# Feed-forward up-projection with a seven-product block scheme: preparation of the token-side factors and their slots in the block pools

A Trainium2 kernel in Tile, reviewed for correctness before it was run.

## The reference

~~~python
import jax, jax.numpy as jnp
from jax import lax
import numpy as np
D_MODEL = 1024
BATCH = 1
SEQ = 1024
DEPTH = 1
CONV_WIDTH = D_MODEL
CONV_K = 3
HEAD_DIM = 64
N_Q_HEADS = 8
N_KV_HEADS = 2
GQA_GROUP = N_Q_HEADS // N_KV_HEADS
WINDOW = 128
BLOCK = WINDOW
ROPE_THETA = 10000.0
Q_WIDTH = N_Q_HEADS * HEAD_DIM
KV_WIDTH = N_KV_HEADS * HEAD_DIM
D_FF = 2816
FFN_CONV_K = 3
EPS = 1e-5
IN_SIZES = (CONV_WIDTH, CONV_WIDTH, CONV_WIDTH, Q_WIDTH, KV_WIDTH, KV_WIDTH, D_MODEL, D_MODEL)
IN_WIDTH = sum(IN_SIZES)
IN_SPLITS = tuple(int(c) for c in np.cumsum(IN_SIZES)[:-1])
kernel_name = "hybrid_shortconv_swa_sinks_convffn"
def rmsnorm(x, w):
    xf = x.astype(jnp.float32)
    xf = xf * lax.rsqrt(jnp.mean(xf * xf, axis=-1, keepdims=True) + EPS)
    return xf.astype(x.dtype) * w
def causal_dwconv(v, w, b=None):
    k_taps = w.shape[0]
    s = v.shape[1]
    vp = jnp.pad(v, ((0, 0), (k_taps - 1, 0), (0, 0)))
    y = sum(w[i] * vp[:, i:i + s] for i in range(k_taps))
    if b is not None:
        y = y + b
    return y
def rope_tables(positions, dtype):
    inv_freq = ROPE_THETA ** (-jnp.arange(0, HEAD_DIM, 2, dtype=jnp.float32) / HEAD_DIM)
    ang = positions.astype(jnp.float32)[..., None] * inv_freq
    return jnp.cos(ang)[:, :, None, :].astype(dtype), jnp.sin(ang)[:, :, None, :].astype(dtype)
def apply_rope(x, cos, sin):
    x1, x2 = jnp.split(x, 2, axis=-1)
    return jnp.concatenate([x1 * cos - x2 * sin, x2 * cos + x1 * sin], axis=-1)
def sliding_window_attention(q, k, v, sinks):
    b, s = q.shape[:2]
    nb = s // BLOCK
    qb = q.reshape(b, nb, BLOCK, N_KV_HEADS, GQA_GROUP, HEAD_DIM)
    def with_prev(t):
        tb = t.reshape(b, nb, BLOCK, N_KV_HEADS, HEAD_DIM)
        prev = jnp.pad(tb[:, :-1], ((0, 0), (1, 0), (0, 0), (0, 0), (0, 0)))
        return jnp.concatenate([prev, tb], axis=2)
    kk, vv = with_prev(k), with_prev(v)
    scale = HEAD_DIM ** -0.5
    scores = jnp.einsum('bnqhgd,bnkhd->bnhgqk', qb, kk).astype(jnp.float32) * scale
    q_pos = jnp.arange(BLOCK)[:, None] + BLOCK
    k_pos = jnp.arange(2 * BLOCK)[None, :]
    rel = q_pos - k_pos
    band = (rel >= 0) & (rel < WINDOW)
    not_pad = (jnp.arange(nb)[:, None, None] > 0) | (k_pos[None] >= BLOCK)
    valid = band[None] & not_pad
    scores = jnp.where(valid[None, :, None, None], scores, -jnp.inf)
    sink = sinks.astype(jnp.float32).reshape(N_KV_HEADS, GQA_GROUP)[None, None, :, :, None, None]
    m = jnp.maximum(jnp.max(scores, axis=-1, keepdims=True), sink)
    p = jnp.exp(scores - m)
    denom = jnp.sum(p, axis=-1, keepdims=True) + jnp.exp(sink - m)
    probs = (p / denom).astype(v.dtype)
    out = jnp.einsum('bnhgqk,bnkhd->bnqhgd', probs, vv)
    return out.reshape(b, s, Q_WIDTH)
def setup_inputs(seed: int = 0) -> dict:
    key = jax.random.key(seed)
    ks = jax.random.split(key, 20)
    f32 = jnp.float32
    def nrm(k, shape, scale):
        return jax.random.normal(k, shape, f32) * scale
    x = jax.random.normal(ks[0], (BATCH, SEQ, D_MODEL), f32)
    positions = jnp.broadcast_to(jnp.arange(SEQ, dtype=jnp.int32), (BATCH, SEQ))
    return {
        "x": x,
        "positions": positions,
        "norm_mix_w": 1.0 + nrm(ks[1], (DEPTH, D_MODEL), 0.02),
        "w_in": nrm(ks[2], (DEPTH, D_MODEL, IN_WIDTH), D_MODEL ** -0.5),
        "b_in": nrm(ks[3], (DEPTH, IN_WIDTH), 0.02),
        "conv_mix_w": nrm(ks[4], (DEPTH, CONV_K, CONV_WIDTH), CONV_K ** -0.5),
        "w_conv_out": nrm(ks[5], (DEPTH, CONV_WIDTH, D_MODEL), CONV_WIDTH ** -0.5),
        "w_attn_out": nrm(ks[6], (DEPTH, Q_WIDTH, D_MODEL), Q_WIDTH ** -0.5),
        "b_attn_out": nrm(ks[7], (DEPTH, D_MODEL), 0.02),
        "sinks": nrm(ks[8], (DEPTH, N_Q_HEADS), 1.0),
        "w_mix_out": nrm(ks[9], (DEPTH, D_MODEL, D_MODEL), D_MODEL ** -0.5),
        "norm_ffn_w": 1.0 + nrm(ks[10], (DEPTH, D_MODEL), 0.02),
        "w_ffn_up": nrm(ks[11], (DEPTH, D_MODEL, 2 * D_FF), D_MODEL ** -0.5),
        "ffn_conv_w": nrm(ks[12], (DEPTH, FFN_CONV_K, D_FF), FFN_CONV_K ** -0.5),
        "ffn_conv_b": nrm(ks[13], (DEPTH, D_FF), 0.02),
        "w_ffn_down": nrm(ks[14], (DEPTH, D_FF, D_MODEL), D_FF ** -0.5),
        "norm_final_w": 1.0 + nrm(ks[15], (D_MODEL,), 0.02),
    }
def reference(x, positions, norm_mix_w, w_in, b_in, conv_mix_w, w_conv_out, w_attn_out,
              b_attn_out, sinks, w_mix_out, norm_ffn_w, w_ffn_up, ffn_conv_w, ffn_conv_b,
              w_ffn_down, norm_final_w):
    b, s, _ = x.shape
    cos, sin = rope_tables(positions, x.dtype)
    for l in range(DEPTH):
        u = rmsnorm(x, norm_mix_w[l])
        proj = u @ w_in[l] + b_in[l]
        cb, cc, cx, q, k, v, g_conv, g_attn = jnp.split(proj, IN_SPLITS, axis=-1)
        y_conv = (cb * causal_dwconv(cc * cx, conv_mix_w[l])) @ w_conv_out[l]
        q = apply_rope(q.reshape(b, s, N_Q_HEADS, HEAD_DIM), cos, sin)
        k = apply_rope(k.reshape(b, s, N_KV_HEADS, HEAD_DIM), cos, sin)
        v = v.reshape(b, s, N_KV_HEADS, HEAD_DIM)
        y_attn = sliding_window_attention(q, k, v, sinks[l]) @ w_attn_out[l] + b_attn_out[l]
        merged = jax.nn.sigmoid(g_conv) * y_conv + jax.nn.sigmoid(g_attn) * y_attn
        x = x + merged @ w_mix_out[l]
        u = rmsnorm(x, norm_ffn_w[l])
        up, gate = jnp.split(u @ w_ffn_up[l], 2, axis=-1)
        a = causal_dwconv(up, ffn_conv_w[l], ffn_conv_b[l])
        x = x + (jax.nn.silu(a) * gate) @ w_ffn_down[l]
    return rmsnorm(x, norm_final_w)
_drawn_inputs = setup_inputs
def setup_inputs(seed=0):
    import zlib
    import numpy as np
    out = dict(_drawn_inputs(seed))
    spreads = {}
    factors = {'norm_mix_w': 2.783,
     'b_attn_out': 44.096,
     'sinks': 64.0,
     'norm_ffn_w': 12.652,
     'ffn_conv_b': 17.574,
     'norm_final_w': 8.172,
     'b_in': 3.464}
    for name, (base, spread) in spreads.items():
        noise = np.random.default_rng([zlib.crc32(name.encode()), seed]).standard_normal(out[name].shape)
        drawn = base * np.exp(spread * noise) if base else spread * noise
        out[name] = __import__('jax').numpy.asarray(drawn.astype(out[name].dtype))
    for name, factor in factors.items():
        out[name] = (out[name] * factor).astype(out[name].dtype)
    return out
~~~

## The kernel before

This version deadlocked:

~~~text
DeadlockException: Deadlock detected!
Tile b22l_5631 (needed by I-5633, InstTensorTensor from kernel.py::104) is waiting for a slot of tag 'blk' of pool 'blka' (bufs=8); all of that tag's slots are held by b11h_5406, b11l_5407, b21h_5410, b21l_5411, b22h_5630, bt4h_5623, bt4l_5624, uf11_5404.
If the tiles on a line above must be live at the same time, raise bufs= for their tag or give some of them another tag.
  line 866, in kernel: with tile.TileContext(nc, schedule_with_timeline_sim=True) as tc:
~~~

~~~python
from contextlib import ExitStack
import numpy as np
import concourse.bass as bass
import concourse.tile as tile
from concourse import mybir
from concourse._compat import with_exitstack
F32 = mybir.dt.float32
F32R = mybir.dt.float32r
I32 = mybir.dt.int32
AF = mybir.ActivationFunctionType
ALU = mybir.AluOpType
P = 128
D = 1024
T = 1024
KC = D // P
NT = T // P
DFF = 2816
NF = DFF // P
NG = NF // 2
HD = 64
WIN = 128
EPS = 1e-5
N_ACT = 16
N_TMP = 2
N_WARM = (16, 2, 5)
SCALE = HD ** -0.5
MAGIC = 12582912.0
TWO_PI = 6.283185307179586
NEG = -3.0e38
COL_BIN = 0
COL_CW = COL_BIN + 46
COL_BAO = COL_CW + 24
COL_FW = COL_BAO + 8
COL_FB = COL_FW + 3 * NF
COL_SINK = COL_FB + NF
N_COL = COL_SINK + 8
CST_ID = 0
CST_FREQ = 128
CST_MASK = CST_FREQ + 32
N_CST = CST_MASK + 512
U_Q, U_K, U_V = 0, 4, 5
U_C, U_X, U_B = 6, 14, 22
U_GC, U_GA = 30, 38
def pieces_of_inv_two_pi(n):
    from fractions import Fraction
    rest = 1 / (2 * Fraction(314159265358979323846264338327950288419716939937510, 10 ** 50))
    out = []
    for _ in range(n):
        e = 0
        while rest * Fraction(2) ** e < 2 ** 11:
            e += 1
        k = int(rest * Fraction(2) ** e)
        out.append(float(Fraction(k) / Fraction(2) ** e))
        rest -= Fraction(k) / Fraction(2) ** e
    return out
@with_exitstack
def hybrid_kernel(ctx, tc, x, pos, cst, pcol, norms, w_in, w_ao, w_co, w_mix, w_up, w_down, out):
    nc = tc.nc
    const = ctx.enter_context(tc.tile_pool(name="const", bufs=1))
    small = ctx.enter_context(tc.tile_pool(name="small", bufs=3))
    actp = ctx.enter_context(tc.tile_pool(name="actp", bufs=N_ACT))
    tmpp = ctx.enter_context(tc.tile_pool(name="tmpp", bufs=N_TMP))
    rawp = ctx.enter_context(tc.tile_pool(name="rawp", bufs=2))
    psum = ctx.enter_context(tc.tile_pool(name="psum", bufs=4, space=bass.MemoryType.PSUM))
    dram = ctx.enter_context(tc.tile_pool(name="dram", bufs=1, space=bass.MemoryType.DRAM))
    midp = tc.alloc_tile_pool(name="midp", bufs=2)
    wp = tc.alloc_tile_pool(name="wp", bufs=3)
    big = tc.alloc_tile_pool(name="big", bufs=1, side="right")
    def act(name, dt=F32, shape=(P, T)):
        return actp.tile(list(shape), dt, name=name, tag="act")
    def tmp(name, dt=F32, shape=(P, T)):
        return tmpp.tile(list(shape), dt, name=name, tag="tmp")
    def mid(name, dt=F32, shape=(P, 4, T)):
        return midp.tile(list(shape), dt, name=name, tag="mid")
    def ps(name, shape=(P, T)):
        return psum.tile(list(shape), F32, name=name, tag="mm")
    cst_sb = const.tile([P, N_CST], F32, name="cst_sb")
    pcol_sb = const.tile([P, N_COL], F32, name="pcol_sb")
    ident = cst_sb[:, CST_ID:CST_ID + P]
    masks = [cst_sb[:, CST_MASK + 256 * i:CST_MASK + 256 * (i + 1)] for i in range(2)]
    eps = const.tile([P, 1], F32, name="eps")
    def pc(i):
        return pcol_sb[:, i:i + 1]
    def norm_weights(i):
        wb = act(f"nw{i}")
        tc.keep_in_program_order(nc.scalar.dma_start(wb, norms[i:i + 1, :].broadcast_to([P, D])))
        return wb
    def load_unit(src, name):
        raw = rawp.tile([P, 1024], F32, name=f"raw_{name}", tag="raw")
        nc.sync.dma_start(raw, src)
        return raw
    def split_unit(raw, name, spare=False, eng=None):
        if spare:
            hi, lo = act(f"wh_{name}", F32R), act(f"wl_{name}", F32R)
        else:
            hl = wp.tile([P, 2, 1024], F32R, name=f"w_{name}", tag="w")
            hi, lo = hl[:, 0], hl[:, 1]
        split(raw, hi, lo, eng)
        return hi, lo
    def unit(src, name, spare=False):
        return split_unit(load_unit(src, name), name, spare)
    def split(src, hi, lo, eng=None):
        first = nc.scalar.copy(hi, src)
        (eng or nc.vector).tensor_sub(lo, src, hi.bitcast(F32))
        return first
    def mm3(dst, ah, al, bh, bl, first, last):
        nc.tensor.matmul(dst, ah, bh, start=first, stop=False)
        nc.tensor.matmul(dst, ah, bl, start=False, stop=False)
        nc.tensor.matmul(dst, al, bh, start=False, stop=last)
    def rstd_of(sums, name):
        st = small.tile([P, 6], F32, name=f"st_{name}", tag="st")
        if len(sums) > 1:
            nc.vector.tensor_add(st[:, 0:1], sums[0], sums[1])
            sums = [st[:, 0:1]]
        nc.scalar.activation(st[:, 2:3], sums[0], AF.Sqrt, bias=eps, scale=1.0 / D)
        nc.vector.tensor_scalar(st[:, 1:2], sums[0], 1.0 / D, EPS, op0=ALU.mult, op1=ALU.add)
        nc.vector.reciprocal(st[:, 3:4], st[:, 2:3])
        nc.vector.scalar_tensor_tensor(st[:, 4:5], st[:, 3:4], st[:, 1:2], st[:, 3:4], op0=ALU.mult, op1=ALU.mult)
        nc.vector.tensor_scalar(st[:, 4:5], st[:, 4:5], -0.5, 1.5, op0=ALU.mult, op1=ALU.add)
        nc.vector.tensor_mul(st[:, 5:6], st[:, 3:4], st[:, 4:5])
        return st[:, 5:6]
    def square_sum(xt, junk, name):
        ss = small.tile([P, 1], F32, name=f"ss_{name}", tag="ss", bufs=4)
        nc.scalar.activation(junk, xt, AF.Square, accum_out=ss)
        return ss
    def norm_rows(xt, wb, name):
        y = act(f"y_{name}")
        r = rstd_of([square_sum(xt, y, name)], name)
        nc.vector.scalar_tensor_tensor(y, xt, r, wb, op0=ALU.mult, op1=ALU.mult)
        return y
    turned = {}
    def norm_cols(y, u, t, name, step=None):
        if step is not True:
            tp = turned[name] = ps(f"tp_{name}", (P, KC, P))
            for kc in range(KC):
                nc.tensor.transpose(tp[:, kc], y[:, kc * P:(kc + 1) * P], ident)
        if step is not False:
            cols = slice(t * P, (t + 1) * P)
            split(turned[name], u[:, 0, :, cols], u[:, 1, :, cols])
    def gemm_part(acc, w, u, cols, kcs=range(KC)):
        for kc in kcs:
            f = slice(kc * P, (kc + 1) * P)
            mm3(acc[:, cols], w[0][:, f], w[1][:, f], u[:, 0, kc, cols], u[:, 1, kc, cols], kc == 0, kc == KC - 1)
    halves = [slice(h * 512, (h + 1) * 512) for h in range(2)]
    def gemm_feat(w, u, name):
        acc = ps(f"ps_{name}")
        for cols in halves:
            gemm_part(acc, w, u, cols)
        return acc
    def rope_angles():
        v = nc.vector
        c = pieces_of_inv_two_pi(5)
        rt = mid("rt")
        cost, sint = [rt[:, i].rearrange("p (t a b f) -> p t a b f", t=NT, a=2, b=2) for i in range(2)]
        ang, rr, f, acc, a1, ri = [rt[:, 2 + i // 4, (i % 4) * 256:(i % 4 + 1) * 256].rearrange("p (t f) -> p t f", t=NT) for i in range(6)]
        a1r, ri, a2 = a1.bitcast(F32R), ri.bitcast(I32), ang
        yield v.tensor_copy(posf, posi)
        yield v.tensor_mul(ang, posf.unsqueeze(2).broadcast_to([P, NT, 32]),
                           cst_sb[:, CST_FREQ:CST_FREQ + 32].unsqueeze(1).broadcast_to([P, NT, 32]))
        yield v.tensor_copy(a1r, ang)
        yield v.tensor_sub(ang, ang, a1)
        yield v.tensor_scalar_mul(f, a1, c[0])
        yield v.tensor_copy(ri, f)
        yield v.tensor_copy(rr, ri)
        yield v.tensor_sub(acc, f, rr)
        v = nc.gpsimd
        for a, ci in ((a2, c[0]), (a1, c[1]), (a2, c[1]), (a1, c[2])):
            yield v.tensor_scalar_mul(f, a, ci)
            yield v.tensor_scalar_add(rr, f, MAGIC)
            yield v.tensor_scalar_sub(rr, rr, MAGIC)
            yield v.tensor_sub(f, f, rr)
            yield v.tensor_add(acc, acc, f)
        v = nc.vector
        for a, ci in ((a2, c[2]), (a1, c[3]), (a2, c[3]), (a1, c[4])):
            yield v.scalar_tensor_tensor(acc, a, ci, acc, op0=ALU.mult, op1=ALU.add)
        yield v.tensor_scalar_add(f, acc, MAGIC)
        yield v.tensor_scalar_sub(f, f, MAGIC)
        yield v.tensor_sub(ang, acc, f)
        yield v.tensor_scalar_add(acc, acc, 0.25)
        yield v.tensor_scalar_add(f, acc, MAGIC)
        yield v.tensor_scalar_sub(f, f, MAGIC)
        yield v.tensor_sub(rr, acc, f)
        for i in range(2):
            for dst, src, sign in ((cost, rr, 1), (sint, ang, 2 * i - 1)):
                nc.scalar.activation(dst[:, :, :, i], src.unsqueeze(2).broadcast_to([P, NT, 2, 32]), AF.Sin, scale=sign * TWO_PI)
        tables.extend([cost, sint])
    def turn_on(n=99):
        for _ in zip(range(n), angles):
            pass
    def rope_table(src, name):
        tp = ps(f"tp_{name}", (P, NT, P))
        for t in range(NT):
            nc.tensor.transpose(tp[:, t], src[:, t].rearrange("p a b f -> p (a b f)"), ident)
        dst = act(name)
        nc.scalar.copy(dst, tp.rearrange("p t q -> p (t q)"))
        return dst
    posi = const.tile([P, NT], I32, name="posi")
    warm = const.tile([P, 1], F32, name="warm")
    posf = const.tile([P, NT], F32, name="posf")
    u = big.tile([P, 2, KC, T], F32R, name="u1", tag="u")
    tables = []
    angles = rope_angles()
    xts, ys, early, ps_early = {}, {}, {}, {}
    zero = const.tile([P, 512], mybir.dt.bfloat16, name="zero")
    def keep_warm(n):
        z = ps("warm_up", (P, 512))
        for _ in range(n):
            nc.tensor.matmul(z, zero[:, :P], zero, start=True, stop=True)
    def load_x(t):
        xts[t] = act(f"x_{t}")
        nc.sync.dma_start(xts[t], x[t * P:(t + 1) * P, :])
    def rows_of(t):
        ys[t] = norm_rows(xts[t], wb, f"a{t}")
    def cols_of(t, step=None):
        norm_cols(ys[t], u, t, f"a{t}", step)
    def part(name, qt):
        if qt == 0:
            ps_early[name] = ps(f"ps_{name}")
        cols = slice(qt * 256, (qt + 1) * 256)
        for a, b in ((0, 0), (1, 0), (0, 1)):
            for kc in range(KC):
                f = slice(kc * P, (kc + 1) * P)
                nc.tensor.matmul(ps_early[name][:, cols], early[name][a][:, f], u[:, b, kc, cols],
                                 start=(a + b + kc) == 0, stop=b == 1 and kc == KC - 1)
    with tc.manual_schedule(engines={mybir.EngineType.PE, mybir.EngineType.Activation, mybir.EngineType.DVE, mybir.EngineType.SP, mybir.EngineType.Pool}):
        nc.vector.memset(eps, EPS)
        nc.scalar.activation(warm, eps, AF.Sqrt)
        nc.gpsimd.memset(zero, 0.0)
        keep_warm(N_WARM[0])
        load_x(0)
        nc.scalar.dma_start(posi, pos)
        nc.scalar.dma_start(cst_sb[:, CST_FREQ:CST_MASK], cst[:, CST_FREQ:CST_MASK])
        wb = act("nw0")
        nc.sync.dma_start(wb, norms[0:1, :].broadcast_to([P, D]))
        load_x(1)
        nc.sync.dma_start(cst_sb[:, :CST_FREQ], cst[:, :CST_FREQ])
        raw_k = load_unit(w_in[U_K], "k")
        load_x(2)
        load_x(3)
        raw_q0 = load_unit(w_in[U_Q], "q0")
        load_x(4)
        turn_on(2)
        rows_of(0)
        turn_on(1)
        rows_of(1)
        cols_of(0, False)
        keep_warm(N_WARM[1])
        cols_of(0, True)
        early["k"] = split_unit(raw_k, "k", eng=nc.gpsimd)
        turn_on(5)
        cols_of(1)
        keep_warm(N_WARM[2])
        raw_q1 = load_unit(w_in[U_Q + 1], "q1")
        load_x(5)
        load_x(6)
        load_x(7)
        nc.sync.dma_start(pcol_sb, pcol)
        nc.sync.dma_start(cst_sb[:, CST_MASK:], cst[:, CST_MASK:])
        rows_of(2)
        turn_on(20)
        early["q0"] = split_unit(raw_q0, "q0")
        rows_of(3)
        part("k", 0)
        cols_of(2)
        early["q1"] = split_unit(raw_q1, "q1")
        rows_of(4)
        part("q0", 0)
        cols_of(3)
        rows_of(5)
        part("q1", 0)
        part("k", 1)
        cols_of(4)
        rows_of(6)
        part("q0", 1)
        cols_of(5)
        rows_of(7)
        turn_on(4)
        part("q1", 1)
        part("k", 2)
        cols_of(6)
        turn_on(7)
        part("q0", 2)
        cols_of(7)
        turn_on()
        part("q1", 2)
        part("k", 3)
        table_cos = rope_table(tables[0], "cos")
        w_q2 = unit(w_in[U_Q + 2], "q2")
        part("q0", 3)
        table_sin = rope_table(tables[1], "sin")
        part("q1", 3)
    def rope_load(acc, col, name):
        r, sw = act(f"r_{name}"), act(f"sw_{name}")
        nc.scalar.activation(r, acc, AF.Identity, bias=pc(col))
        for b in range(4):
            o = b ^ 1
            nc.gpsimd.dma_start(sw[b * 32:(b + 1) * 32], r[o * 32:(o + 1) * 32])
        return r, sw, name
    def rope(part):
        r, sw, name = part
        q = tmp(f"q_{name}")
        nc.vector.tensor_mul(q, r, cos)
        nc.vector.tensor_mul(sw, sw, sin)
        nc.vector.tensor_add(q, q, sw)
        return q
    own = [slice(0, HD), slice(HD, P)]
    other = [own[1], own[0]]
    qs = [mid(f"qs{g}", F32R) for g in range(2)]
    ks = [act(f"ks{g}", F32R) for g in range(2)]
    kl = act("kl", F32R)
    def rope_keys(part):
        k = rope(part)
        for g in range(2):
            split(k[own[g]], ks[g][own[g]], kl[own[g]])
        for g in range(2):
            nc.vector.tensor_copy(ks[g][other[g]], ks[g][own[g]].bitcast(F32))
    def rope_queries(part, c):
        q = rope(part)
        for g in range(2):
            split(q[own[g]], qs[g][own[g], c], qs[g][other[g], c])
    turn = {"k": rope_load(ps_early["k"], COL_BIN + U_K, "k")}
    for i in range(2):
        turn[i] = rope_load(ps_early[f"q{i}"], COL_BIN + U_Q + i, f"q{i}")
    cos, sin = table_cos, table_sin
    ps_q2 = gemm_feat(w_q2, u, "q2")
    rope_keys(turn["k"])
    turn[2] = rope_load(ps_q2, COL_BIN + U_Q + 2, "q2")
    for i in range(2):
        rope_queries(turn[i], i)
    turn[3] = rope_load(gemm_feat(unit(w_in[U_Q + 3], "q3"), u, "q3"), COL_BIN + U_Q + 3, "q3")
    for i in range(2, 4):
        rope_queries(turn[i], i)
    pv = gemm_feat(unit(w_in[U_V], "v"), u, "v")
    vraw = act("vraw")
    nc.scalar.activation(vraw, pv, AF.Identity, bias=pc(COL_BIN + U_V))
    steps = [(n, g) for n in range(NT) for g in range(2)]
    fillers = [(U_GA + j, act) for j in range(8)] + [(U_C, tmp), (U_X, None)]
    filled = [None] * len(fillers)
    w_fill, ps_fill = {}, {}
    def fill_split(f, raw):
        w_fill[f] = split_unit(raw, f"fill{f}")
    def fill_part(f, h, kcs):
        if h == 0 and kcs[0] == 0:
            ps_fill[f] = ps(f"ps_fill{f}")
        gemm_part(ps_fill[f], w_fill[f], u, halves[h], kcs)
    def fill_evict(f):
        col, alloc = fillers[f]
        filled[f] = alloc(f"fill{f}")
        return nc.scalar.activation(filled[f], ps_fill[f], AF.Identity, bias=pc(COL_BIN + col))
    class Step:
        def __init__(self, i):
            self.n, self.g = steps[i]
            self.name = f"{self.n}{self.g}"
            self.queries = slice(self.n * P, (self.n + 1) * P)
        def scores(self):
            rows, g = own[self.g], self.g
            w0 = max(0, self.n - 1) * P
            kc = slice(w0, w0 + 256)
            self.s = ps(f"s{self.name}", (P, 4, 256))
            for c in range(4):
                nc.tensor.matmul(self.s[:, c], qs[g][:, c, self.queries], ks[g][:, kc], start=True, stop=False)
                nc.tensor.matmul(self.s[:, c], qs[g][rows, c, self.queries], kl[rows, kc], start=False, stop=True)
        def maxima(self):
            self.p = tmp(f"p{self.name}", F32, (P, 4, 256))
            self.st = st = small.tile([P, 5, 4], F32, name=f"sm{self.name}", tag="sm")
            for c in range(4):
                nc.vector.tensor_tensor_reduce(
                    out=self.p[:, c], in0=self.s[:, c], in1=masks[0 if self.n == 0 else 1], scale=SCALE,
                    scalar=pc(COL_SINK + 4 * self.g + c), op0=ALU.add, op1=ALU.max, accum_out=st[:, 0, c:c + 1])
            nc.vector.tensor_scalar_mul(st[:, 1], st[:, 0], -1.0)
            nc.vector.tensor_add(st[:, 3], st[:, 1], pcol_sb[:, COL_SINK + 4 * self.g:COL_SINK + 4 * self.g + 4])
        def exps(self):
            p, st = self.p, self.st
            for c in range(4):
                nc.scalar.activation(p[:, c], p[:, c], AF.Exp, bias=st[:, 1, c:c + 1], accum_out=st[:, 2, c:c + 1])
            nc.scalar.activation(st[:, 4], st[:, 3], AF.Exp)
        def norms(self):
            p, st = self.p, self.st
            nc.vector.tensor_add(st[:, 2], st[:, 2], st[:, 4])
            nc.vector.reciprocal(st[:, 3], st[:, 2])
            nc.vector.tensor_mul(p, p, st[:, 3].unsqueeze(2).broadcast_to([P, 4, 256]))
        def turn(self):
            self.pt = pt = ps(f"pt{self.name}", (P, 2, 4, P))
            for k2 in range(2):
                for c in range(4):
                    nc.tensor.transpose(pt[:, k2, c], self.p[:, c, k2 * P:(k2 + 1) * P], ident)
        def split(self):
            self.hl = [act(f"p{x}{self.name}", F32R, (P, 2, 4, P)) for x in "hl"]
            split(self.pt, *self.hl)
        def values(self):
            n0 = max(0, self.n - 1)
            self.o = ps(f"o{self.name}", (P, 4, P))
            for i in range(4):
                nc.tensor.matmul(self.o, vs[self.g][:, n0 + i // 2], self.hl[i % 2][:, i // 2], start=i == 0, stop=i == 3)
        def rest(self):
            self.os = act(f"os{self.name}", F32, (P, 4, P))
            r = other[self.g]
            return nc.scalar.copy(self.os[r], self.o[r])
        def total(self):
            r = own[self.g]
            nc.vector.tensor_add(self.os[r], self.o[r], self.os[other[self.g]])
        def store(self):
            r = own[self.g]
            return split(self.os[r], qs[0][r, :, self.queries], qs[1][r, :, self.queries])
    for f in range(2):
        fill_split(f, load_unit(w_in[U_GA + f], f"fill{f}"))
    fill_part(0, 0, range(KC))
    fill_part(0, 1, range(KC))
    tv = ps("tv", (P, NT, P))
    for t in range(NT):
        nc.tensor.transpose(tv[:, t], vraw[:, t * P:(t + 1) * P], ident)
    vs = [act(f"vs{g}", F32R, (P, NT, P)) for g in range(2)]
    for g in range(2):
        split(tv[:, :, own[g]], vs[g][:, :, own[g]], vs[g][:, :, other[g]])
    tc.keep_in_program_order(nc.scalar.activation(warm, eps, AF.Exp))
    raws = {}
    with tc.manual_schedule(engines={mybir.EngineType.PE, mybir.EngineType.Activation, mybir.EngineType.DVE}):
        st = [Step(i) for i in range(len(steps))]
        fill_part(1, 0, range(KC))
        st[0].scores()
        fill_evict(0)
        st[0].maxima()
        fill_part(1, 1, range(KC))
        st[0].exps()
        st[0].norms()
        fill_split(2, load_unit(w_in[U_GA + 2], "fill2"))
        for i, step in enumerate(st):
            nxt = st[i + 1] if i + 1 < len(st) else None
            prev = st[i - 1] if i else None
            f, h = 2 + i // 2, i % 2
            if h == 0 and f + 1 < len(fillers):
                raws[f + 1] = load_unit(w_in[fillers[f + 1][0]], f"fill{f + 1}")
            if nxt:
                nxt.scores()
            if h == 0:
                fill_evict(f - 1)
            if prev:
                prev.rest()
            step.turn()
            if nxt:
                nxt.maxima()
            if prev:
                prev.total()
            step.split()
            if nxt:
                nxt.exps()
            fill_part(f, h, range(KC))
            if nxt is st[-1]:
                nxt.norms()
            if prev:
                prev.store()
            if nxt and nxt is not st[-1]:
                nxt.norms()
            if f + 1 in raws and h == 1:
                fill_split(f + 1, raws[f + 1])
            if i == len(st) - 3:
                raw_ao = [load_unit(w_ao[q], f"ao{q}") for q in range(2)]
            if i == len(st) - 1:
                wa = [split_unit(raw_ao[0], "ao0")]
            step.values()
        st[-1].rest()
        st[-1].total()
        after_attention = st[-1].store().ins
        wa.append(split_unit(raw_ao[1], "ao1"))
    gas = filled[:8]
    def conv_c(i):
        c = tmp(f"c{i}")
        nc.scalar.activation(c, gemm_feat(unit(w_in[U_C + i], f"c{i}"), u, f"c{i}"), AF.Identity, bias=pc(COL_BIN + U_C + i))
        return c
    def conv_x(i, c, px=None):
        if px is None:
            px = gemm_feat(unit(w_in[U_X + i], f"x{i}"), u, f"x{i}")
        nc.vector.scalar_tensor_tensor(c, px, pc(COL_BIN + U_X + i), c, op0=ALU.add, op1=ALU.mult)
        t = tmp(f"cv{i}")
        nc.vector.tensor_scalar_mul(t, c, pc(COL_CW + 2 * 8 + i))
        nc.vector.scalar_tensor_tensor(t[:, 1:], c[:, :-1], pc(COL_CW + 8 + i), t[:, 1:], op0=ALU.mult, op1=ALU.add)
        nc.vector.scalar_tensor_tensor(t[:, 2:], c[:, :-2], pc(COL_CW + i), t[:, 2:], op0=ALU.mult, op1=ALU.add)
        return t
    def conv_b(i, t, z):
        pb = gemm_feat(unit(w_in[U_B + i], f"b{i}"), u, f"b{i}")
        nc.vector.scalar_tensor_tensor(t, pb, pc(COL_BIN + U_B + i), t, op0=ALU.add, op1=ALU.mult)
        split(t, z[:, i % 2, 0], z[:, i % 2, 1])
    t_0 = conv_x(0, filled[8], ps_fill[9])
    ms = gas
    for q in range(4):
        if q > 1:
            wa.append(unit(w_ao[q], f"ao{q}"))
        for jj in range(2):
            j = 2 * q + jj
            with tc.issue_after(after_attention):
                nc.scalar.activation(gas[j], gas[j], AF.Sigmoid)
            ya = ps(f"ya{j}")
            for cols in halves:
                for c in range(4):
                    f = slice((jj * 4 + c) * P, (jj * 4 + c + 1) * P)
                    mm3(ya[:, cols], wa[q][0][:, f], wa[q][1][:, f], qs[0][:, c, cols], qs[1][:, c, cols], c == 0, c == 3)
            nc.vector.scalar_tensor_tensor(ms[j], ya, pc(COL_BAO + j), gas[j], op0=ALU.add, op1=ALU.mult)
    ycs = [None] * 8
    zs = [None] * 4
    def conv_out(gr, hc):
        wc = unit(w_co[gr, hc], f"co{gr}{hc}")
        z = zs[gr]
        for jj in range(4):
            j = 4 * hc + jj
            yp = ps(f"yp{gr}{j}")
            for cols in halves:
                for k2 in range(2):
                    f = slice(k2 * 512 + jj * P, k2 * 512 + (jj + 1) * P)
                    mm3(yp[:, cols], wc[0][:, f], wc[1][:, f], z[:, k2, 0, cols], z[:, k2, 1, cols], k2 == 0, k2 == 1)
            if gr == 0:
                ycs[j] = act(f"yc{j}")
                nc.vector.tensor_copy(ycs[j], yp)
            else:
                nc.vector.tensor_add(ycs[j], yp, ycs[j])
    for gr in range(4):
        z = zs[gr] = mid(f"z{gr}", F32R, (P, 2, 2, T))
        if gr == 0:
            t = t_0
        else:
            c = conv_c(2 * gr)
            conv_out(gr - 1, 0)
            t = conv_x(2 * gr, c)
            conv_out(gr - 1, 1)
        conv_b(2 * gr, t, z)
        c = conv_c(2 * gr + 1)
        t = conv_x(2 * gr + 1, c)
        conv_b(2 * gr + 1, t, z)
    merged = []
    def gate_conv(j):
        gs = tmp(f"gc{j}")
        nc.scalar.activation(gs, gemm_feat(unit(w_in[U_GC + j], f"gc{j}"), u, f"gc{j}"), AF.Sigmoid, bias=pc(COL_BIN + U_GC + j))
        return gs
    def merge(j, gs):
        nc.vector.tensor_mul(gs, gs, ycs[j])
        nc.vector.tensor_add(gs, gs, ms[j])
        hi, lo = act(f"mh{j}", F32R), act(f"ml{j}", F32R)
        split(gs, hi, lo)
        merged.append((hi, lo))
    def token_tile(pairs, wts, t, name):
        yp = ps(f"{name}_{t}")
        tok = slice(t * P, (t + 1) * P)
        for hc in range(2):
            dst = yp[:, hc * 512:(hc + 1) * 512]
            for k, (hi, lo) in enumerate(pairs):
                wh, wl = wts[k // 2][hc]
                f = slice((k % 2) * 512, (k % 2 + 1) * 512)
                mm3(dst, hi[:, tok], lo[:, tok], wh[:, f], wl[:, f], k == 0, k == len(pairs) - 1)
        return yp
    def token_weights(w, gr, name, spare=False):
        return [unit(w[gr, hc], f"{name}{gr}{hc}", spare) for hc in range(2)]
    x1 = [None] * NT
    def add_first(t, yp):
        if t % 4 == 0:
            x1m = mid(f"x1_{t // 4}")
            for i in range(4):
                x1[t + i] = x1m[:, i]
        xr = tmp(f"xr{t}")
        tc.keep_in_program_order(nc.sync.dma_start(xr, x[t * P:(t + 1) * P, :]))
        nc.vector.tensor_add(x1[t], yp, xr)
    def add_next(t, yp):
        nc.vector.tensor_add(x1[t], yp, x1[t])
    def token_group(pairs, w, gr, name, add):
        wts = [token_weights(w, gr, name)]
        for t in range(NT):
            add(t, token_tile(pairs, wts, t, f"{name}p{gr}"))
    gs = gate_conv(0)
    conv_out(3, 0)
    gs1 = gate_conv(1)
    conv_out(3, 1)
    merge(0, gs)
    merge(1, gs1)
    for j in range(2, 4):
        merge(j, gate_conv(j))
    token_group(merged[0:2], w_mix, 0, "mx", add_first)
    for j in range(4, 6):
        merge(j, gate_conv(j))
    for j in range(6, 8):
        merge(j, gate_conv(j))
    tc.keep_in_program_order(nc.scalar.activation(warm, eps, AF.Sqrt))
    token_group(merged[2:4], w_mix, 1, "mx", add_next)
    wb = norm_weights(1)
    big.release()
    blka = tc.alloc_tile_pool(name="blka", bufs=8, side="right", reuse_waits="tile")
    xsp = dram.tile([NT, P, D], F32, name="xsp")
    hsp = dram.tile([NF, P, T], F32, name="hsp")
    def blk(pool, name, dt=F32R, shape=(P, 4, 512)):
        return pool.tile(list(shape), dt, name=name, tag="blk")
    uf = {}
    bs = {}
    def rows2(t):
        ys[t] = norm_rows(x1[t], wb, f"b{t}")
        nc.gpsimd.dma_start(xsp[t], x1[t])
    def cols2(t):
        th, cols = t // 4, slice(t % 4 * P, (t % 4 + 1) * P)
        tp = ps(f"tp_b{t}", (P, KC, P))
        for kc in range(KC):
            nc.tensor.transpose(tp[:, kc], ys[t][:, kc * P:(kc + 1) * P], ident)
        for kh in range(2):
            if (kh, th) not in uf:
                uf[kh, th] = blk(blka, f"uf{kh}{th}", F32)
            nc.scalar.copy(uf[kh, th][:, :, cols], tp[:, kh * 4:(kh + 1) * 4])
    def parts_of(pool, key, name):
        if key not in bs:
            bs[key] = blk(pool, f"b{name}h"), blk(pool, f"b{name}l")
        return bs[key]
    def block_parts(pool, key, src, cols, name):
        hi, lo = parts_of(pool, key, name)
        split(src, hi[:, :, cols], lo[:, :, cols])
    whole = slice(0, 512)
    wts = [token_weights(w_mix, 2, "mx", True), token_weights(w_mix, 3, "mx")]
    raws_up, parts_up, sums_up = {}, {}, {}
    where = {1: 0, 2: 1, 4: 2}
    def load_up(p):
        pools = (rawp, "raw") if p == 0 else (actp, "act")
        raws_up[p] = [pools[0].tile([P, 2, 512], F32, name=f"ru{p}{i}", tag=pools[1]) for i in range(2)]
        for i in range(2):
            nc.sync.dma_start(raws_up[p][i], w_up[p, i])
    def block_of(p, i):
        return raws_up[p][i // 2][:, i % 2]
    def sum_up(p, j, eng):
        if p not in sums_up:
            sums_up[p] = blk(blkb, f"su{p}", F32)
        st = sums_up[p]
        a, b = {1: (block_of(p, 3), block_of(p, 2)), 2: (st[:, 0], block_of(p, 0)),
                3: (block_of(p, 0), block_of(p, 3)), 4: (st[:, 1], block_of(p, 1))}[j]
        eng.tensor_add(st[:, j - 1], a, b)
    def prep_up(p, q, eng=None):
        eng = eng or nc.vector
        for j in {6: (1, 2), 7: (3,), 3: (4,)}.get(q, ()):
            sum_up(p, j, eng)
        src = block_of(p, where[q]) if q in where else sums_up[p][:, {5: 0, 6: 1, 7: 2, 3: 3}[q]]
        t = parts_up[p, q] = act(f"pu{p}{q}", F32R, (P, 2, 512))
        split(src, t[:, 0], t[:, 1])
    pz, pxy, tabs = {}, {}, {}
    factor = {1: "11", 2: "21", 3: "22", 4: "t4", 5: "t1", 6: "t2", 7: "t3"}
    def bank(p, q):
        if q in (1, 2, 6):
            if p not in pz:
                pz[p] = ps(f"pz{p}", (P, 2, 512))
            return pz[p][:, 0 if q < 6 else 1]
        if p not in pxy:
            pxy[p] = ps(f"pxy{p}", (P, 2, 512))
        return pxy[p][:, 0 if q in (7, 4) else 1]
    def product(p, q):
        dst, w, (bh, bl) = bank(p, q), parts_up[p, q], bs[factor[q]]
        more = q in (2, 4, 3)
        for kc in range(4):
            f = slice(kc * P, (kc + 1) * P)
            first, last = kc == 0 and not more, kc == 3
            for i, (a, b) in enumerate(((w[:, 0, f], bh), (w[:, 0, f], bl), (w[:, 1, f], bh))):
                nc.tensor.matmul(dst, a, b[:, kc], start=first and i == 0, stop=last and i == 2, skip_group_check=more)
    def after(p, q):
        v = nc.vector
        if q == 1:
            tabs[p] = act(f"uv{p}", F32, (P, 2, 512)), rawp.tile([P, T], F32, name=f"ga{p}", tag="raw"), tmp(f"gt{p}")
            nc.scalar.copy(tabs[p][0][:, 0], pz[p][:, 0])
            return
        uv, a, t = tabs[p]
        if q == 6:
            v.tensor_sub(uv[:, 0], pz[p][:, 1], uv[:, 0])
        elif q == 7:
            v.tensor_add(uv[:, 1], pxy[p][:, 0], uv[:, 0])
        elif q == 5:
            v.tensor_sub(a[:, 512:], uv[:, 1], pxy[p][:, 1])
        elif q == 4:
            v.tensor_add(a[:, :512], pxy[p][:, 0], uv[:, 0])
            nc.scalar.activation(t, a, AF.Identity, bias=pc(COL_FB + p), scale=pc(COL_FW + 2 * NF + p))
            v.scalar_tensor_tensor(t[:, 1:], a[:, :-1], pc(COL_FW + NF + p), t[:, 1:], op0=ALU.mult, op1=ALU.add)
            v.scalar_tensor_tensor(t[:, 2:], a[:, :-2], pc(COL_FW + p), t[:, 2:], op0=ALU.mult, op1=ALU.add)
            nc.scalar.activation(t, t, AF.Silu)
        elif q == 3:
            v.tensor_sub(uv[:, 0], pxy[p][:, 1], uv[:, 0])
            v.tensor_mul(t[:, :512], pz[p][:, 0], t[:, :512])
            v.tensor_mul(t[:, 512:], uv[:, 0], t[:, 512:])
            nc.gpsimd.dma_start(hsp[p], t)
    for t in range(NT):
        add_next(t, token_tile(merged[4:8], wts, t, "mxp2"))
        rows2(t)
        if t > 1:
            cols2(t - 2)
        if t == 4:
            load_up(0)
        if t == 6:
            for kh, key in ((0, "11"), (1, "21")):
                block_parts(blka, key, uf[kh, 0], whole, key)
            prep_up(0, 1)
            prep_up(0, 2)
    wp.release()
    midp.release()
    blkb = tc.alloc_tile_pool(name="blkb", bufs=7, reuse_waits="tile")
    tn = {}
    def token_sums(h, eng):
        c = slice(h * 256, (h + 1) * 256)
        b11, b12, b21, b22 = [uf[k][:, :, c] for k in ((0, 0), (0, 1), (1, 0), (1, 1))]
        tn[1, h] = tmp(f"tn1{h}", F32, (P, 4, 256))
        tn[3, h] = act(f"tn3{h}", F32, (P, 4, 256))
        eng.tensor_sub(tn[1, h], b11, b12)
        yield block_parts(blkb, "t1", tn[1, h], c, "t1")
        eng.tensor_add(tn[1, h], tn[1, h], b22)
        yield block_parts(blkb, "t2", tn[1, h], c, "t2")
        eng.tensor_sub(tn[3, h], b12, b22)
        yield block_parts(blkb, "t3", tn[3, h], c, "t3")
        eng.tensor_sub(tn[1, h], b21, tn[1, h])
        yield block_parts(blka, "t4", tn[1, h], c, "t4")
    g0, g1 = token_sums(0, nc.gpsimd), token_sums(1, nc.vector)
    product(0, 1)
    product(0, 2)
    load_up(1)
    after(0, 1)
    cols2(6)
    next(g0)
    cols2(7)
    prep_up(1, 1)
    prep_up(1, 2)
    product(1, 1)
    product(1, 2)
    next(g1)
    next(g0)
    next(g1)
    after(1, 1)
    prep_up(0, 6)
    prep_up(1, 6)
    load_up(2)
    next(g0)
    next(g1)
    prep_up(0, 7)
    prep_up(1, 7)
    prep_up(0, 5)
    prep_up(1, 5)
    next(g0)
    next(g1)
    block_parts(blka, "22", uf[1, 1], whole, "22")
    LEAD = 6
    order = [(p, q) for q in (6, 7, 5, 4, 3) for p in range(2)]
    order += [(p, q) for p in range(2, NF) for q in (1, 6, 7, 5, 4, 2, 3)]
    made = set(parts_up)
    with tc.manual_schedule(engines={mybir.EngineType.PE, mybir.EngineType.Activation, mybir.EngineType.DVE, mybir.EngineType.SP}):
        for n, (p, q) in enumerate(order):
            product(p, q)
            if n:
                after(*order[n - 1])
            if n + LEAD < len(order):
                p2, q2 = order[n + LEAD]
                if q2 == 1 and p2 > 2:
                    pass
                if q2 == 7 and p2 + 1 < NF and p2 + 1 not in raws_up:
                    load_up(p2 + 1)
                if (p2, q2) not in made:
                    prep_up(p2, q2)
        after(*order[-1])
    wb = norm_weights(2)
    squares = act("squares")
    KEEP = 5
    def down_parts(c, half):
        raw = act(f"rd{half}{c}")
        nc.sync.dma_start(raw, w_down[c])
        w = blk(blka, f"wd{half}{c}", F32R, (P, 2, T))
        split(raw, w[:, 0], w[:, 1])
        hr = rawp.tile([P, 512], F32, name=f"hr{half}{c}", tag="raw")
        nc.sync.dma_start(hr, hsp[c, :, half * 512:(half + 1) * 512])
        h = act(f"hp{half}{c}", F32R, (P, 2, 512))
        split(hr, h[:, 0], h[:, 1])
        return h, w
    def down_products(yp, i, c, hc, part):
        h, w = part
        tok = slice(i * P, (i + 1) * P)
        mm3(yp[:, hc * 512:(hc + 1) * 512], h[:, 0, tok], h[:, 1, tok], w[:, 0, hc * 512:(hc + 1) * 512],
            w[:, 1, hc * 512:(hc + 1) * 512], c == 0, c == NF - 1)
    def finish(t, yp, pieces, products):
        rows = slice(t * P, (t + 1) * P)
        xt, y = tmp(f"xt{t}"), act(f"y_f{t}")
        nc.sync.dma_start(xt, xsp[t])
        sums = []
        for i, cols in enumerate(pieces):
            products(cols)
            nc.vector.tensor_add(xt[:, cols], yp[:, cols], xt[:, cols])
            sums.append(square_sum(xt[:, cols], squares[:, cols], f"f{t}{i}"))
            nc.vector.tensor_mul(y[:, cols], xt[:, cols], wb[:, cols])
        r = rstd_of(sums, f"f{t}")
        if t == NT - 1:
            nc.scalar.mul(y[:, halves[0]], y[:, halves[0]], r)
            nc.sync.dma_start(out[rows, halves[0]], y[:, halves[0]])
            nc.vector.tensor_scalar_mul(y[:, halves[1]], y[:, halves[1]], r)
            nc.scalar.dma_start(out[rows, halves[1]], y[:, halves[1]])
        else:
            nc.scalar.mul(y, y, r)
            nc.sync.dma_start(out[rows, :], y)
    for half in range(2):
        yps = [ps(f"dnp{half}{i}") for i in range(4)]
        for c in range(NF - KEEP):
            part = down_parts(c, half)
            for i in range(4):
                for hc in range(2):
                    down_products(yps[i], i, c, hc, part)
        kept = [(c, down_parts(c, half)) for c in range(NF - KEEP, NF)]
        for i in range(4):
            last = half == 1 and i == 3
            def products(cols):
                for hc in range(cols.start // 512, cols.stop // 512):
                    for c, part in kept:
                        down_products(yps[i], i, c, hc, part)
            finish(half * 4 + i, yps[i], halves if last else [slice(0, D)], products)
    blkb.release()
    blka.release()
def _units_of_columns(w, starts):
    cols = np.concatenate([np.asarray(s) for s in starts])
    v = w[:, cols].reshape(KC, P, len(starts), P)
    return np.ascontiguousarray(v.transpose(2, 1, 0, 3)).reshape(len(starts), P, KC * P)
def _units_of_row_pairs(w):
    n = w.shape[0] // (2 * P)
    v = w.reshape(n, 2, P, 2, 512)
    return np.ascontiguousarray(v.transpose(0, 3, 2, 1, 4)).reshape(n, 2, P, 1024)
def _layout(x, positions, norm_mix_w, w_in, b_in, conv_mix_w, w_conv_out, w_attn_out, b_attn_out, sinks,
            w_mix_out, norm_ffn_w, w_ffn_up, ffn_conv_w, ffn_conv_b, w_ffn_down, norm_final_w):
    a = np.arange
    q0, k0 = 3 * D, 3 * D + 512
    starts = [np.concatenate([q0 + c * HD + a(HD), q0 + (4 + c) * HD + a(HD)]) for c in range(4)]
    starts += [k0 + a(P), k0 + P + a(P)]
    for base in (D, 2 * D, 0, k0 + 2 * P, k0 + 2 * P + D):
        starts += [base + j * P + a(P) for j in range(8)]
    win = _units_of_columns(w_in[0], starts)
    rows = np.concatenate([np.concatenate([c * HD + a(HD), (4 + c) * HD + a(HD)]) for c in range(4)])
    wao = w_attn_out[0][rows].reshape(4, P, 4, 2, P).transpose(2, 1, 3, 0, 4)
    wu = np.stack([w_ffn_up[0][:, DFF:], w_ffn_up[0][:, :DFF]]).reshape(2, 2, 4, P, NF, P)
    wu = np.stack([wu[0, 0], wu[0, 1], wu[1, 1], wu[1, 0]]).reshape(2, 2, 4, P, NF, P)
    cols = [
        b_in[0][np.stack(starts, 1)],
        conv_mix_w[0].reshape(3 * 8, P).T,
        b_attn_out[0].reshape(8, P).T,
        ffn_conv_w[0].reshape(3 * NF, P).T,
        ffn_conv_b[0].reshape(NF, P).T,
        np.broadcast_to(sinks[0][None, :], (P, 8)),
    ]
    cst = np.zeros((P, N_CST), np.float32)
    cst[:, CST_ID:CST_ID + P] = np.eye(P, dtype=np.float32)
    q, k = a(P)[:, None], a(256)[None, :]
    cst[:, CST_MASK:CST_MASK + 256] = np.where(k <= q, 0.0, NEG)
    rel = q + P - k
    cst[:, CST_MASK + 256:CST_MASK + 512] = np.where((rel >= 0) & (rel < WIN), 0.0, NEG)
    expo = -(2.0 * a(32)) / HD
    cst[:, CST_FREQ:CST_FREQ + 32] = np.power(10000.0, expo).astype(np.float32)
    return {
        "x": x[0],
        "pos": positions.reshape(NT, P).T,
        "cst": cst,
        "pcol": np.concatenate(cols, axis=1),
        "norms": np.stack([norm_mix_w[0], norm_ffn_w[0], norm_final_w]),
        "w_in": win,
        "w_ao": wao.reshape(4, P, 1024),
        "w_co": _units_of_row_pairs(w_conv_out[0]),
        "w_mix": _units_of_row_pairs(w_mix_out[0]),
        "w_up": wu.transpose(4, 0, 3, 1, 2, 5).reshape(NF, 2, P, 2, 512),
        "w_down": w_ffn_down[0].reshape(NF, P, D),
    }
def kernel(**inputs):
    import concourse.bacc as _bacc
    from concourse.bass_utils import run_bass_kernel_spmd as _run
    laid = _layout(**{n: np.asarray(v) for n, v in inputs.items()})
    nc = _bacc.Bacc("TRN2", target_bir_lowering=False, num_devices=1)
    arrays, args = {}, []
    for name, v in laid.items():
        v = np.ascontiguousarray(v)
        arrays[f"in_{name}"] = v
        args.append(nc.dram_tensor(f"in_{name}", v.shape, mybir.dt.from_np(v.dtype), kind="ExternalInput").ap())
    args.append(nc.dram_tensor("out_0", (T, D), F32, kind="ExternalOutput").ap())
    with tile.TileContext(nc, schedule_with_timeline_sim=True) as tc:
        hybrid_kernel(tc, *args)
    r = _run(nc, [arrays], core_ids=[0])
    return np.asarray(r.results[0]["out_0"]).reshape(1, T, D)
~~~

## The change

The feed-forward up and gate projection is computed as a Winograd-style 2×2 block product with seven products per feature block, each in split fp32r form. The change reorders how the token-side factors get their slots. The "22" factor is split before "t4", and the last step of `token_sums` only forms the fourth sum in place. That way `uf11` and `uf10` can be freed for the "t4" pair, and eight slots of `blka` suffice.

~~~diff
--- before.py
+++ after.py
@@ -699,10 +699,9 @@
         eng.tensor_add(tn[1, h], tn[1, h], b22)
         yield block_parts(blkb, "t2", tn[1, h], c, "t2")
         eng.tensor_sub(tn[3, h], b12, b22)
         yield block_parts(blkb, "t3", tn[3, h], c, "t3")
-        eng.tensor_sub(tn[1, h], b21, tn[1, h])
-        yield block_parts(blka, "t4", tn[1, h], c, "t4")
+        yield eng.tensor_sub(tn[1, h], b21, tn[1, h])
     g0, g1 = token_sums(0, nc.gpsimd), token_sums(1, nc.vector)
     product(0, 1)
     product(0, 2)
     load_up(1)
@@ -726,11 +725,13 @@
     prep_up(0, 7)
     prep_up(1, 7)
     prep_up(0, 5)
     prep_up(1, 5)
+    block_parts(blka, "22", uf[1, 1], whole, "22")
     next(g0)
     next(g1)
-    block_parts(blka, "22", uf[1, 1], whole, "22")
+    for h in range(2):
+        block_parts(blka, "t4", tn[1, h], slice(h * 256, (h + 1) * 256), "t4")
     LEAD = 6
     order = [(p, q) for q in (6, 7, 5, 4, 3) for p in range(2)]
     order += [(p, q) for p in range(2, NF) for q in (1, 6, 7, 5, 4, 2, 3)]
     made = set(parts_up)
~~~

## The check

The check is the build for the chip, then a run in the instruction-level simulator with its race detector on. The run must end, and the outputs must be finite and agree with the reference within bounds. The ways it can end:

A. it passes
B. a data race: two accesses to the same memory (SBUF, PSUM or DRAM) that nothing orders, a PSUM bank conflict among them
C. a semaphore race: a wait that different increments can meet, or an increment or clear that is not ordered with a wait and can change what the wait sees
D. deadlock or hang: instructions wait on each other for ever, whether the build finds the cycle, the simulator stops, or the run times out
E. NaN or inf turns up in an output or on the way
F. wrong values: finite, but they differ from the reference by more than the check allows
G. a read of memory that was never written or still holds another tile's data, or an access out of bounds
H. the build refuses the kernel: no space, an operand or instruction that the hardware rules do not allow, or a check of the builder such as low-precision accumulation
I. the chip stops the program with an error

## The review, before the run

**Slots of `blka` (8), the subject of the change.** Before "22", the slots hold uf00, uf10, uf01, uf11 and the pairs b11 and b21.
- uf00 is free after step 1 of both generators, and uf01 after step 3. Those two slots serve b22h and b22l.
- The "22" split then frees uf11, and the step-4 `eng.tensor_sub(tn[1, h], b21, tn[1, h])` frees uf10. Those two serve bt4h and bt4l.
- No release depends on a tile that is still waiting, so the reported cycle is gone.
- Each generator is advanced four times before the new loop. The t4 column slices and shapes (4×256) match.

**Slots of `blkb` (7).** First writes run t1h, t1l, t2h, t2l, su0, su1, t3h, t3l, so t3l waits for su0.
- su0 ends with `prep_up(0, 3)` at n=2 of the loop. That needs products (0,6) and (1,6) at most, not t3.
- The old deadlock report lists only b22l, which suggests t3l already got its slot this way.
- su2 takes su1's slot after n=3. Later su tiles follow one another.

**Other pools.**
- `tmp`: tn10 and tn11 fill both slots until the t4 split. gt0 is first written in `after(0, 4)`, which is later.
- `raw`: ru00 and ru01 have ended by n=2, and ga0 starts at n=5.
- `act`: the loop needs about 7 pu, 4 ru and 2 uv, which is below 16.
- PSUM: pz0, pz1, pxy0 and pxy1 fill the four slots. pz2 waits for `after(0, 3)`, issued before `product(2, 1)`.
- Down phase: five kept weight tiles leave three `blka` slots rolling.

**Races and unwritten reads.** Tile orders all these accesses. `hsp` and `xsp` are DRAM tiles with tracked dependencies. Both halves of `a` are written before the convolution reads them. SBUF pool sizes are unchanged.

**Algebra of the seven products.** Call the kernel's products K1 to K7, with the gate row negated relative to Winograd.
- t1 = B11−B12, t2 = B22+B11−B12, t3 = B12−B22 and t4 = B21−t2 are consistent with `sum_up`.
- `after` needs uv0 = K1, then U2 = K6−K1. From that follow up th1 = U2+K7−K5, up th0 = U2+K7+K4 and gate th1 = K5+K3−U2. Gate th0 is K1+K2.
- For p ≥ 2 the order `(1, 6, 7, 5, 4, 2, 3)` copies K1 out of `pz[p][:, 0]` before product 2 arrives. That is right.

**Least trusted place: the preamble for p = 0 and 1.** It runs `product(0, 1)`, `product(0, 2)`, `load_up(1)`, `after(0, 1)`.
- `bank` returns `pz[p][:, 0 if q < 6 else 1]`, so q=1 and q=2 share one bank.
- `more = q in (2, 4, 3)` gives product 2 `start=False`. The Trainium skill's PSUM page says such a matmul adds where the written bit is set, and product 1 has set it.
- The copy `nc.scalar.copy(tabs[p][0][:, 0], pz[p][:, 0])` comes later in program order, so Tile makes it read K1+K2. The same holds for `product(1, 1)`, `product(1, 2)`, `after(1, 1)`.

U2 therefore becomes K6−K1−K2. Up th0 and up th1 are each wrong by −K2, and gate th1 by +K2. Only gate th0 is right. No later line compensates: the loop for p < 2 runs only `(6, 7, 5, 4, 3)` through the same `after`.

K2 is half of a gate projection, as large as the values it corrupts. Two of 22 feature blocks (256 of 2816 channels) are wrong at every token. With `norm_ffn_w` scaled by 12.652, the feed-forward term dominates the residual. The relative output error is about sqrt(2/22) ≈ 0.3, finite and far beyond rounding. The previous version stopped at the build, so its values were never checked.

A 5%, B 2%, C 1%, D 13%, E 1%, F 74%, G 2%, H 2%, I 0%

Forecast: F.

## The result

The version gave wrong values.

~~~text
output 0 (1, 1024, 1024): relative error 2.663e-01 (under 2e-2 is asked for); farthest at (0, 661, 52): -2.229180097579956 for 12.283734321594238
~~~

## The repair

A later version passed the same check. Against the failing version:

~~~diff
--- before.py
+++ after.py
@@ -619,16 +619,19 @@
         return raws_up[p][i // 2][:, i % 2]
     def sum_up(p, j, eng):
         if p not in sums_up:
-            sums_up[p] = blk(blkb, f"su{p}", F32)
-        st = sums_up[p]
-        a, b = {1: (block_of(p, 3), block_of(p, 2)), 2: (st[:, 0], block_of(p, 0)),
-                3: (block_of(p, 0), block_of(p, 3)), 4: (st[:, 1], block_of(p, 1))}[j]
-        eng.tensor_add(st[:, j - 1], a, b)
+            sums_up[p] = [act(f"su{p}{i}", F32, (P, 2, 512)) for i in range(2)] if p == 0 else blk(blkb, f"su{p}", F32)
+        st = sum_of(p)
+        a, b = {1: (block_of(p, 3), block_of(p, 2)), 2: (st[0], block_of(p, 0)),
+                3: (block_of(p, 0), block_of(p, 3)), 4: (st[1], block_of(p, 1))}[j]
+        eng.tensor_add(st[j - 1], a, b)
+    def sum_of(p):
+        t = sums_up[p]
+        return [t[i // 2][:, i % 2] if p == 0 else t[:, i] for i in range(4)]
     def prep_up(p, q, eng=None):
         eng = eng or nc.vector
         for j in {6: (1, 2), 7: (3,), 3: (4,)}.get(q, ()):
             sum_up(p, j, eng)
-        src = block_of(p, where[q]) if q in where else sums_up[p][:, {5: 0, 6: 1, 7: 2, 3: 3}[q]]
+        src = block_of(p, where[q]) if q in where else sum_of(p)[{5: 0, 6: 1, 7: 2, 3: 3}[q]]
         t = parts_up[p, q] = act(f"pu{p}{q}", F32R, (P, 2, 512))
         split(src, t[:, 0], t[:, 1])
     pz, pxy, tabs = {}, {}, {}
@@ -703,23 +706,23 @@
         yield eng.tensor_sub(tn[1, h], b21, tn[1, h])
     g0, g1 = token_sums(0, nc.gpsimd), token_sums(1, nc.vector)
     product(0, 1)
+    after(0, 1)
+    load_up(1)
+    cols2(6)
     product(0, 2)
-    load_up(1)
-    after(0, 1)
-    cols2(6)
     next(g0)
     cols2(7)
     prep_up(1, 1)
     prep_up(1, 2)
     product(1, 1)
-    product(1, 2)
+    after(1, 1)
     next(g1)
     next(g0)
     next(g1)
-    after(1, 1)
-    prep_up(0, 6)
-    prep_up(1, 6)
+    prep_up(0, 6, nc.gpsimd)
+    product(1, 2)
     load_up(2)
+    prep_up(1, 6, nc.gpsimd)
     next(g0)
     next(g1)
     prep_up(0, 7)
~~~

## Which parts matter

Each of these was run through the same check:

- only the part of the repair at lines 706 to 709 (from `product(0, 2)`) of the failing version: gave wrong values ("output 0 (1, 1024, 1024): relative error 1.894e-01 (under 2e-2 is asked for); farthest at (0, 838, 879): 2.9687018394470215 for -9.078248023986816")
- only the part of the repair at lines 715 to 715 (from `product(1, 2)`) of the failing version: gave wrong values ("output 0 (1, 1024, 1024): relative error 2.173e-01 (under 2e-2 is asked for); farthest at (0, 837, 515): -23.403213500976562 for -10.67009162902832")
- the repair without its part at lines 706 to 709 (from `product(0, 2)`) of the failing version: gave wrong values ("output 0 (1, 1024, 1024): relative error 1.935e-01 (under 2e-2 is asked for); farthest at (0, 146, 551): -11.732288360595703 for -24.654184341430664")
- the repair without its part at lines 719 to 723 (from `after(1, 1)`) of the failing version: gave wrong values ("output 0 (1, 1024, 1024): relative error 9.833e-02 (under 2e-2 is asked for); farthest at (0, 210, 556): 5.208102703094482 for -1.9087275266647339")

## Why

**The fault.** The preamble for blocks 0 and 1 takes the copy of product 1 out of PSUM only after product 2 has been added to it. In code order block 0 runs `product(0, 1)`, `product(0, 2)`, `load_up(1)`, `after(0, 1)`. Block 1 runs `product(1, 1)`, `product(1, 2)`, three `next` calls, then `after(1, 1)`.

Both products use the same bank, because `bank` returns `pz[p][:, 0 if q < 6 else 1]`. In `product`, `more = q in (2, 4, 3)` makes every matmul of product 2 run with `start=False`, so it adds to what product 1 left. The later `nc.scalar.copy(tabs[p][0][:, 0], pz[p][:, 0])` depends on both writes and therefore reads K1+K2, where K1 to K7 are the seven products.

**How the error spreads.** `after` should form U2 = K6−K1 at q=6. It forms K6−K1−K2.
- Up, token half 1 (`uv[:, 1]` minus K5), is off by −K2.
- Up, token half 0 (`pxy[p][:, 0]` plus `uv[:, 0]`), is off by −K2.
- Gate, token half 1 (`pxy[p][:, 1]` minus `uv[:, 0]`), is off by +K2.
- Gate, token half 0, reads `pz[p][:, 0]`, which is meant to be K1+K2, and is right.

Blocks from 2 on are safe. Their order is `(1, 6, 7, 5, 4, 2, 3)`, and the loop calls `after(*order[n - 1])` one product later, so K1 is copied after product 6 and before product 2. Two blocks of 22 are wrong, every number is finite, and the output is off by 0.2663.

**What repairs it.** Two moves cure the arithmetic: `after(0, 1)` now precedes `product(0, 2)`, and `after(1, 1)` now precedes `product(1, 2)`.

The runs of parts separate the two blocks.
- With only the lines from 706 the error is 0.1894. This fits block 1 alone being wrong.
- The repair without those lines gives 0.1935, which fits block 0 alone being wrong. Added as squares the two give about 0.271, near the 0.2663 of the full fault.
- The repair without lines 719 to 723 gives 0.0983. Line 715 turns `product(1, 2)` into `after(1, 1)`, and the line that puts the product back is in the omitted part. Product 2 of block 1 therefore never runs, and its gate for token half 0 lacks K2. The farthest point, token 210, lies in that half.
- With only line 715 the error is 0.2173. Block 0 has the old fault and block 1 lacks product 2; the squares of 0.1935 and 0.0983 sum to 0.217 squared.

So line 715 and the reinserted `product(1, 2)` are two ends of one move; line 715 without the other end was run and fails, and the other end without line 715 was not run.

**What has nothing to do with the values.** Moving the sums of block 0 from a `blkb` tile to two `act` tiles (`sum_of`) changes where they live and leaves the additions the same. Passing `nc.gpsimd` to `prep_up` for q=6 changes the engine of the two sums; the low-part subtraction stays on the Vector engine, because `prep_up` calls `split` without an engine. Moving `load_up(1)` and `cols2(6)` ahead of `product(0, 2)` touches no factor of `product(0, 2)`.

**Not settled.** No run shows the two moves alone, without the `sum_up` and `nc.gpsimd` changes. By the code, the smallest repair would be to move `after(0, 1)` directly behind `product(0, 1)` and `after(1, 1)` directly behind `product(1, 1)`; not run.

## On a chip

The fault would give wrong values on a chip too, with no error raised. The Trainium skill's PSUM page states that a matmul without `first_mm` adds wherever an earlier matmul set the written bit, and the code's order puts the copy after that addition; no chip run is shown.

## The review in hindsight

The review was right, in both the letter and the cause. The deciding step was to read the preamble's call order against `bank` and `more`: "q=1 and q=2 share one bank", and product 2 adds, so a copy placed later reads K1+K2. It then carried the extra K2 through `after` and compared the preamble with the loop order, which explains why only two blocks fail.

It also argued, by counting the slots of `blka` and `blkb`, that the reported cycle was gone, while leaving D at 13%; the run did reach an output. This mattered because the change itself only reorders the splits, and with them the slots; the fault sat in lines the change did not touch and that the earlier build failure had hidden.

Its estimate of about 0.3 came from the share of wrong channels; 0.266 was measured. The step "as large as the values it corrupts" was assumed, not worked out, but the forecast did not depend on it being exact.

## What to carry to other kernels

When several products accumulate into one PSUM bank and an intermediate sum is needed, check that the copy stands in the code after the last product it should contain and before the next one. Dependency tracking keeps the written order; it does not know which partial sum was meant. Compare a hand-written preamble with the steady loop step by step, since here only the preamble had the order wrong. After a repair to a build failure, read the whole kernel for values, because a version that never built never had its numbers checked.
